# A change to a kernel

A Trainium2 kernel in raw Bass for eight cores. Each change is traced through the code before it is run; then its result is given, and at the end why.

## The inputs

From the reference program:

~~~python
D_MODEL = 2048
BATCH = 1
SEQ = 512
DEPTH = 1
CONV_WIDTH = D_MODEL // 2
CONV_K = 3
MLSTM_WIDTH = D_MODEL - CONV_WIDTH
MLSTM_HEADS = 4
MLSTM_V = MLSTM_WIDTH // MLSTM_HEADS
MLSTM_QK = MLSTM_V // 2
MLSTM_CHUNK = 64
N_GATE_COLS = 2 * 2 * MLSTM_HEADS
IN_SIZES = [CONV_WIDTH, CONV_WIDTH, CONV_WIDTH,
            MLSTM_HEADS * MLSTM_QK, MLSTM_HEADS * MLSTM_QK,
            MLSTM_WIDTH, MLSTM_WIDTH, N_GATE_COLS]
IN_COLS = sum(IN_SIZES)
PEER_HEADS = 8
N_KEYS = 128
N_EXPERTS = N_KEYS * N_KEYS
PEER_TOPK = 16
PEER_KEY_DIM = 256
PEER_BLOCK = 128
LN_EPS = 1e-5
ALPHA = (2 * DEPTH) ** 0.25
BETA = (8 * DEPTH) ** -0.25
kernel_name = 'hybrid_conv_mlstm_peer_deepnorm_adaln'
_drawn_inputs = setup_inputs
def setup_inputs(seed: int = 0) -> dict:
    key = jax.random.key(seed)
    ks = jax.random.split(key, 20)
    D = D_MODEL
    nrm = lambda k, shape, std: jax.random.normal(k, shape, jnp.float32) * std
    f_bias = jnp.linspace(3.0, 6.0, MLSTM_HEADS)
    gate_offset = jnp.tile(jnp.stack([jnp.zeros(MLSTM_HEADS), f_bias])[None], (2, 1, 1)).reshape(N_GATE_COLS)
    b_in = nrm(ks[5], (DEPTH, IN_COLS), 0.02).at[:, -N_GATE_COLS:].add(gate_offset)
    return {
        'x': nrm(ks[0], (BATCH, SEQ, D), 1.0),
        'c': nrm(ks[1], (BATCH, D), 1.0),
        'w_ada': nrm(ks[2], (DEPTH, D, 6 * D), D ** -0.5),
        'b_ada': nrm(ks[3], (DEPTH, 6 * D), 0.02),
        'w_in': nrm(ks[4], (DEPTH, D, IN_COLS), D ** -0.5),
        'b_in': b_in,
        'conv_w': nrm(ks[6], (DEPTH, CONV_K, CONV_WIDTH), CONV_K ** -0.5),
        'conv_b': nrm(ks[7], (DEPTH, CONV_WIDTH), 0.02),
        'mlstm_norm_w': 1.0 + nrm(ks[8], (DEPTH, MLSTM_WIDTH), 0.02),
        'w_out': nrm(ks[9], (DEPTH, D, D), BETA * D ** -0.5),
        'ln1_w': 1.0 + nrm(ks[10], (DEPTH, D), 0.02),
        'ln1_b': nrm(ks[11], (DEPTH, D), 0.02),
        'peer_wq': nrm(ks[12], (DEPTH, D, PEER_HEADS * PEER_KEY_DIM), D ** -0.5),
        'peer_subkeys': nrm(ks[13], (DEPTH, PEER_HEADS, 2, N_KEYS, PEER_KEY_DIM // 2), (PEER_KEY_DIM // 2) ** -0.5),
        'peer_u': nrm(ks[14], (DEPTH, N_EXPERTS, D), D ** -0.5),
        'peer_v': nrm(ks[15], (DEPTH, N_EXPERTS, D), BETA),
        'ln2_w': 1.0 + nrm(ks[16], (DEPTH, D), 0.02),
        'ln2_b': nrm(ks[17], (DEPTH, D), 0.02),
    }
def setup_inputs(seed=0):
    import zlib
    import numpy as np
    out = dict(_drawn_inputs(seed))
    spreads = {}
    factors = {'conv_b': 3.76, 'mlstm_norm_w': 6.079, 'ln2_w': 2.894, 'ln2_b': 2.826}
    for name, (base, spread) in spreads.items():
        noise = np.random.default_rng([zlib.crc32(name.encode()), seed]).standard_normal(out[name].shape)
        drawn = base * np.exp(spread * noise) if base else spread * noise
        out[name] = __import__('jax').numpy.asarray(drawn.astype(out[name].dtype))
    for name, factor in factors.items():
        out[name] = (out[name] * factor).astype(out[name].dtype)
    return out
~~~

## The kernel

This version passes the check below. Parts that the changes do not touch are left out, as marked.

~~~python
from contextlib import ExitStack
import numpy as np
import concourse.bass as bass
from concourse import mybir
ALU = mybir.AluOpType
ACT = mybir.ActivationFunctionType
F32 = mybir.dt.float32
U32 = mybir.dt.uint32
AX_X = mybir.AxisListType.X
NCORES = 8
P = 128
T, D = 512, 2048
OWN = T // NCORES
F = D // 2
HALO, UOWN = OWN + 2, OWN + 32
NT, KD = T // P, D // P
CH = 512
NC = D // CH
HEADS, DK, DV = 4, 128, 256
HT = HEADS * OWN
PH, TOPK, NK = 8, 16, 128
NE = NK * NK
LN_EPS = 1e-5
ALPHA = 2.0 ** 0.25
LOWEST = float(np.finfo(np.float32).min)
KB = 1024
SH1, SC1, G1, SH2, SC2, G2 = range(6)
GB_COL, GC_COL, HIN_COL, Q_COL, K_COL, V_COL, O_COL, GATE_COL = 0, 1024, 2048, 3072, 3584, 4096, 5120, 6144
QUERY_PAIRS = {"wqA": (0, 2), "wqB": (1, 3)}
PARTS = 4
PART_K = KD // PARTS
def chunk_loads(*chunks):
    return [(c, q) for c in chunks for q in range(PARTS)]
def pair_loads(*chunks):
    return [(c, q) for q in range(PARTS) for c in chunks]
ADA = ("sc1", "sh1", "g1", "sc2", "sh2", "g2")
ADA_V = {"sc1": SC1, "sh1": SH1, "g1": G1, "sc2": SC2, "sh2": SH2, "g2": G2}
def ada_loads(v, first=0, last=KD):
    return [(v, k) for k in range(first, last)]
def quad_loads(*chunks):
    return [(c, q) for q in range(PARTS) for c in chunks]
EARLY = 4
BUSY = 8
G2_FIRST = 8
def g1_pieces(i):
    return EARLY + i * (KD - EARLY) // (KD // 2), EARLY + (i + 1) * (KD - EARLY) // (KD // 2)
def key_loads():
    return [load for i in range(KD // 2) for load in ([("kt", i // 2)] if i % 2 == 0 else []) + ada_loads("g1", *g1_pieces(i))]
LOADS = (ada_loads("sc1") + ada_loads("sh1") + ada_loads("g1", 0, EARLY) + chunk_loads("q0") + key_loads() + ada_loads("sc2") + pair_loads("o0", "o1")
         + ada_loads("sh2") + pair_loads("v0", "v1") + quad_loads("hin0", "hin1", "gc0", "gc1") + pair_loads("gb0", "gb1")
         + pair_loads("out0", "out2") + pair_loads("out1", "out3") + pair_loads("wq0", "wq2") + pair_loads("wq1", "wq3")
         + ada_loads("g2", 0, G2_FIRST))
LOAD = {name: n for n, name in enumerate(LOADS)}
SLOTS = 14
JOINS = {0: list(range(8)), LOAD[("hin0", 0)]: [8, 9, 10, 11], LOAD[("gb0", 0)]: [12, 13]}
HOT_SLOTS = (12, 13)
def ring():
    order, slot = [], []
    for n in range(len(LOADS)):
        order = JOINS.get(n, []) + order
        slot.append(order[0])
        order = order[1:] + order[:1]
    return slot
SLOT = ring()
USE = [SLOT[:n].count(SLOT[n]) for n in range(len(LOADS))]
LAST_USE = [max(n for n in range(len(LOADS)) if SLOT[n] == s) for s in range(SLOTS)]
ENDS = {"o0": "o", "o1": "o", "hin0": "hl", "hin1": "hl", "gc0": "hl", "gc1": "hl", "v0": "hv1", "v1": "hv1", "gb0": "gb", "gb1": "gb", "out0": "outA", "out2": "outA",
        "out1": "outB", "out3": "outB", "wq0": "wqA", "wq2": "wqA", "wq1": "wqB", "wq3": "wqB"}
IN_CHUNKS = {"q0": Q_COL, "o0": O_COL, "o1": O_COL + CH, "v0": V_COL, "v1": V_COL + CH, "hin0": HIN_COL,
             "hin1": HIN_COL + CH, "gc0": GC_COL, "gc1": GC_COL + CH, "gb0": GB_COL, "gb1": GB_COL + CH}
BIASED = ["q0", "o0", "o1", "hin0", "hin1", "gc0", "gc1", "gb0", "gb1"]
JOBS = ([f"xt{k}" for k in range(KD)] + [f"halo{i}" for i in range(3)] + ["sc1", "sh1", "q0", "gates", "qt", "gsum"]
        + [f"g{i}" for i in range(KD // 2)] + ["cols", "s0", "sel", "own_m", "own_e", "s1", "den", "o"]
        + [f"pu{i}" for i in range(KD // 2)] + ["hv0", "hv1", "g1r0", "g1r1", "hin", "gc", "hl", "sc2r0", "sc2r1",
                                                "sh2r0", "sh2r1", "ln1w0", "ln1w1", "ln1b0", "ln1b1", "gb", "ct", "ht",
                                                "gbt", "yt", "outA", "outB", "fold_z1", "fold_x1", "ut0", "ut1",
                                                "wqA", "qtA", "keyA", "ln2w0", "ln2w1", "ln2b0", "ln2b1",
                                                "wqB", "qtB", "keyB"])
BANK = {name: n % 7 for n, name in enumerate(JOBS)}
GROUP, LOOK = 8, 4
BANK |= {"ids": 0, "m": 5, "base": 6, "slots": 6, "wt": 2, "g2r0": 0, "g2r1": 1, "y0": 5, "y1": 6, "fold_z2": 0}
BANK |= {f"ht{i}": 1 + i % 4 for i in range(OWN // LOOK)}
BANK |= {f"look{i}": i % 5 for i in range(OWN // LOOK)}
BANK |= {f"w{i}": (3 + i) % 5 for i in range(OWN // GROUP)}
ADA_BANK = 7
JOBS += (["ids"] + [f"ht{i}" for i in range(OWN // LOOK)] + ["m", "base"] + [f"look{i}" for i in range(OWN // LOOK)]
         + ["slots", "wt"] + [f"w{i}" for i in range(OWN // GROUP)] + ["g2r0", "g2r1", "y0", "y1", "fold_z2"])
JOB = {name: n for n, name in enumerate(JOBS)}
assert len(JOB) == len(JOBS)
BANK_USES = {name: sum(BANK[other] == BANK[name] for other in JOBS[:JOB[name]]) for name in JOBS}
PICKS = PH // 2 * TOPK
CHUNKS = PICKS
BATCH = 16
G2_AMONG, G2_LATE = 52, 12
GATHERS = []
for pick in range(PICKS):
    if pick >= G2_AMONG and pick % 2 == 0 and G2_FIRST + (pick - G2_AMONG) // 2 < G2_LATE:
        GATHERS.append(("g2", G2_FIRST + (pick - G2_AMONG) // 2))
    GATHERS.append(("u", pick))
GATHERS += [("g2", k) for k in range(G2_LATE, KD)]
CHUNK_ORDER = [sum((n >> b & 1) << 5 - b for b in range(6)) for n in range(CHUNKS)]
GATHERS += [("v", c) for c in CHUNK_ORDER]
GATHER = {name: n for n, name in enumerate(GATHERS)}
G_SLOTS = 12
AT_RANK, AT_LOOK, AT_PLACE, AT_HOT, AT_INDEX = 31, 33, 41, 43, 52
LOOK_ORDER = list(range(12, 16)) + list(range(12))
ROW_CHUNK = 8
ROUND = float(2 ** 23)
class Order:
    def __init__(self, eng, sem):
        self.eng, self.sem, self.n = eng, sem, 0
    def mark(self, ins):
        ins.then_inc(self.sem, 1)
        self.n += 1
    def settle(self):
        self.eng.wait_ge(self.sem, self.n)
    def link(self, ins):
        self.mark(ins)
        self.settle()
def build_layer():
    nc = bass.Bass("TRN2", target_bir_lowering=False)
    def dram(name, shape, dt=F32):
        return nc.dram_tensor(name, shape, dt, kind="ExternalInput").ap()
    x_nat = dram("x_nat", [P, NT, D])
    x_halo_d = dram("x_halo", [HALO, D])
    valid_d = dram("valid", [P, 1])
    first_d = dram("first", [P, 1])
    c_d = dram("c", [P, KD])
    ada_d = dram("w_ada", [6, KD, P, D])
    b_ada_d = dram("b_ada", [NC, 6, CH])
    in_d = dram("w_in", [len(IN_CHUNKS), PARTS, P, PART_K, CH])
    kt_d = dram("w_kt", [PARTS, P, HEADS, CH])
    wg_d = dram("w_gate", [P, KD, 32])
    b_own_d = dram("b_own", [len(BIASED), CH])
    b_v_d = dram("b_v", [1, HEADS * DV])
    b_k_d = dram("b_k", [DK, HEADS])
    b_gate_d = dram("b_gate", [16, 1])
    conv_w_d = dram("conv_w", [P, 3, 8])
    conv_b_d = dram("conv_b", [P, 8])
    norm_d = dram("norm_w", [HEADS * DV])
    out_w_d = dram("w_out", [NC, PARTS, P, PART_K, CH])
    wq_d = dram("w_q", [NC, PARTS, P, PART_K, CH])
    sk_d = dram("subkeys", [P, 2 * PH, NK])
    ln_d = dram("ln", [NC, 4, CH])
    pu_d = dram("peer_u", [NE, D])
    pv_d = dram("peer_v", [NE, D])
    out_d = nc.dram_tensor("out", [OWN, D], F32, kind="ExternalOutput").ap()
    with ExitStack() as ctx:
        def at(name, shape, offset, dt=F32):
            return nc.alloc_sbuf_tensor_at(name, shape, dt, offset=offset)
        def sem(name):
            return ctx.enter_context(nc.semaphore(name))
        base = (nc.sbuf_base + 31) // 32 * 32
        XN, UT, GT, PR, V = base + 64 * KB, base + 96 * KB, base + 128 * KB, base + 144 * KB, base + 152 * KB
        slot_at = [base + 8 * KB * i for i in range(8)] + [XN + 8 * KB * i for i in range(4)] + [UT, UT + 8 * KB]
        slots = [at(f"slot{s}", [P, PART_K, CH], slot_at[s]) for s in range(SLOTS)]
        slots_ada = [at(f"slot_ada{s}", [P, D], slot_at[s]) for s in range(SLOTS)]
        xn = at("xn", [P, NT, D], XN)
        u_t = at("u_t", [P, KD, T], UT)
        pu_t = at("pu_t", [P, KD, HT], UT)
        og, conv = at("og", [P, CH], UT + 16 * KB), at("conv", [P, 8, OWN], UT + 18 * KB)
        hin, ch, hl = (at(n, [P, CH], UT + (20 + 2 * i) * KB) for i, n in enumerate(("hin", "ch", "hl")))
        hl_t = at("hl_t", [P, 4, 2, 2], UT + 26 * KB)
        gb, tap = at("gb", [P, CH], UT + 28 * KB), at("tap", [P, 8, OWN], UT + 30 * KB)
        u2_t, q_tok2 = at("u2_t", [P, KD, OWN], UT + 16 * KB), at("q_tok2", [P, 2, CH], UT + 20 * KB)
        q_t2, scores = at("q_t2", [P, 2, 4, P], UT + 24 * KB), at("scores", [P, 4, 2, NK], UT + 28 * KB)
        g_t = at("g_t", [P, KD, HT], GT)
        y_t = at("y_t", [P, KD, OWN], GT)
        hm = at("hm", [P, 2, DV], GT + 8 * KB)
        ch_t = at("ch_t", [P, 8, HALO], GT + 12 * KB)
        pick_at = [GT]
        def scratch(name, shape, dt=F32):
            t = at(name, shape, pick_at[0], dt)
            n = 4
            for m in shape[1:]:
                n *= m
            pick_at[0] += (n + 31) // 32 * 32
            return t
        ws2 = scratch("ws2", [P, 2, NK])
        top_s, top_i, top_f = scratch("top_s", [P, 2, TOPK]), scratch("top_i", [P, 2, TOPK], U32), scratch("top_f", [P, 2, TOPK])
# ... lines 181 to 192 left out
        chosen, junk = at("chosen", [P, NK], GT), at("junk", [P, LOOK, NK], hot_at)
        assert pick_at[0] <= GT + 8 * KB, pick_at[0] - GT
        hot = [at(f"hot{i}", [P, BATCH, NK], a) for i, a in enumerate((PR, GT + 8 * KB, slot_at[HOT_SLOTS[0]], slot_at[HOT_SLOTS[1]]))]
        hot_t = [hot[2], hot[3]] + [at(f"hot_t{i}", [P, BATCH, NK], UT + (16 + 8 * i) * KB) for i in range(2)]
        hot_e = [at(f"hot_e{i}", [P, GROUP, NK], UT + (16 + 4 * i) * KB) for i in range(4)]
# ... lines 198 to 201 left out
        def small(name, shape, dt=F32):
            t = at(name, shape, dedupe_at[0], dt)
            n = 4
            for m in shape[1:]:
                n *= m
            dedupe_at[0] += (n + 31) // 32 * 32
            return t
        split = small("split", [P, 3, P])
        minus_id = small("minus_id", [P, 2, OWN])
        rank, e_t = small("rank", [P, NK]), small("e_t", [P, OWN])
        rank_t, minus_p, c_t, w_t = (small(n, [P, OWN]) for n in ("rank_t", "minus_p", "c_t", "w_t"))
        base_rank = small("base_rank", [P, 1])
        assert dedupe_at[0] <= V + 40 * KB
        bits = at("bits", [P, 2, OWN], cand_at, U32)
        index_f, index = at("index_f", [P, 3, CHUNKS], cand_at), at("index", [P, CHUNKS], hot_at, U32)
        p_w = at("p_w", [P, NT, 2, HT], PR)
        own_rows16 = at("own_rows16", [16, 16, OWN], PR)
        wg, gate_part = at("wg", [P, KD, 32], PR), at("gate_part", [P, T], PR + 2 * KB)
        norm_row = at("norm_row", [P, 2 * DV], PR)
        b_v = at("b_v_row", [1, HEADS * DV], PR + 4 * KB)
        sk_t = at("sk_t", [P, 2 * PH, NK], PR)
        mods = at("mods", [P, 7, CH], V)
# ... lines 224 to 226 left out
        q_tok = at("q_tok", [P, CH // 2], GT + 14 * KB)
        gate_t = at("gate_t", [HEADS, 4, T], V + 16 * KB)
        g_m, g_b = at("g_m", [HEADS, 2, T], V + 24 * KB), at("g_b", [HEADS, 2, T], V + 28 * KB)
        m_own, em_own = at("m_own", [P, 2, HT], V + 24 * KB), at("em_own", [P, 2, HT], V + 26 * KB)
        r_den, n_den = at("r_den", [P, 2, HT], V + 28 * KB), at("n_den", [P, 2, HT], V + 30 * KB)
# ... lines 232 to 239 left out
        def const(name, shape, dt=F32):
            t = at(name, shape, const_at[0], dt)
            n = 4
            for m in shape[1:]:
                n *= m
            const_at[0] += (n + 31) // 32 * 32
            return t
        ident, ones = const("ident", [P, P]), const("ones", [P, P])
        fold, fold_diff, pair = const("fold", [P, P]), const("fold_diff", [P, P]), const("pair", [P, OWN])
        mask = const("mask_sb", [P, NT, 2, OWN])
        iota, earlier = const("iota", [P, NK]), const("earlier", [P, P])
        b_own = const("b_own_sb", [len(BIASED), CH])
        u_own = const("u_own", [P, KD, UOWN])
        q_t = const("q_t", [P, HEADS, OWN])
        cols = const("cols", [P, NT, 3, 2, HEADS])
        cond, c_raw = const("cond", [P, KD]), const("c_raw", [P, KD])
        sc1_c, sh1_c = const("sc1_c", [P, KD]), const("sh1_c", [P, KD])
        conv_w, conv_b = const("conv_w_sb", [P, 3, 8]), const("conv_b_sb", [P, 8])
        first = const("first_sb", [P, 1])
        valid, b_k, b_gate = const("valid_sb", [P, 1]), const("b_k_sb", [P, HEADS]), const("b_gate_sb", [P, 1])
        stat, mv, rstd = const("stat", [P, 5, 4, 6]), const("mv", [P, 5, 2]), const("rstd", [P, 5])
        shift, folded = const("shift", [P, 5]), const("folded", [P, 3])
        assert const_at[0] <= nc.sbuf_usable_end, (const_at[0], nc.sbuf_usable_end)
        gather_after = sorted(LAST_USE[n] for n in range(SLOTS) if n not in HOT_SLOTS)
        gather_at = [slot_at[SLOT[n]] for n in gather_after]
        assert len(gather_at) == G_SLOTS
        gathered = [at(f"gathered{i}", [P, D], gather_at[i]) for i in range(G_SLOTS)]
        ps = ctx.enter_context(nc.psum_tensor("ps", [P, 8, CH], F32))
        def bank(name):
            return ps[:, BANK[name], :]
        x_in = [sem(f"x_in{n}") for n in range(NT)]
        halo_in, x_own_kept = sem("halo_in"), sem("x_own_kept")
        small_in, b_gate_in = sem("small_in"), sem("b_gate_in")
        c_in = sem("c_in")
        slot_in = [sem(f"slot_in{s}") for s in range(SLOTS)]
        slot_free = [sem(f"slot_free{s}") for s in range(SLOTS)]
        ada_done = sem("ada_done")
        mods_in = sem("mods_in")
        norm_in, bv_in, sk_in = (sem(n) for n in ("norm_in", "bv_in", "sk_in"))
        ln_kept = sem("ln_kept")
        const_made = sem("const_made")
        pool_order, dve_order, act_order = sem("pool_order"), sem("dve_order"), sem("act_order")
        job_done = sem("job_done")
        bank_free = [sem(f"bank_free{b}") for b in range(8)]
        c_sigd, cond_made = sem("c_sigd"), sem("cond_made")
        sqrt_asked, sqrt_made = sem("sqrt_asked"), sem("sqrt_made")
        norm_asked, xn_made, halo_made, xt_kept, halo_kept = (sem(n) for n in (
            "norm_asked", "xn_made", "halo_made", "xt_kept", "halo_kept"))
        row_made = sem("row_made")
        row_kept = {v: sem(f"row_kept_{v}") for v in ADA[2:]}
        mod_cols, ut_made, uo_made = sem("mod_cols"), sem("ut_made"), sem("uo_made")
        mods_clear, gate_part_kept, hot_made = sem("mods_clear"), sem("gate_part_kept"), sem("hot_made")
# ... lines 292 to 301 left out
            "u2_made", "u2_doubled", "ut2_kept", "q2_kept", "qt2_kept"))
        fold_asked = sem("fold_asked")
        sc_kept = sem("sc_kept")
        gexp_asked, gexp_made, picked = (sem(n) for n in ("gexp_asked", "gexp_made", "picked"))
        gathered_in = [sem(f"gathered_in{i}") for i in range(G_SLOTS)]
        summed, late_added = sem("summed"), sem("late_added")
        dotted = sem("dotted")
        split_made, hot1_made, hot2_made, m_added = (sem(n) for n in ("split_made", "hot1_made", "hot2_made", "m_added"))
        hot_t_kept, counted, rank_made, looked, slot_made = (sem(n) for n in (
            "hot_t_kept", "counted", "rank_made", "looked", "slot_made"))
        hot_p_made, hot_e_made, hot_e_used, index_made = (sem(n) for n in (
            "hot_p_made", "hot_e_made", "hot_e_used", "index_made"))
        acted, wgt_split, hot_w_made, w_kept = (sem(n) for n in ("acted", "wgt_split", "hot_w_made", "w_kept"))
        out_made, out_sent = sem("out_made"), sem("out_sent")
        block = ctx.enter_context(nc.Block())
        def load_src(name):
            chunk, q = name
            if chunk in ADA:
                return ada_d[ADA_V[chunk], q]
            if chunk == "kt":
                return kt_d[q]
            if chunk in IN_CHUNKS:
                return in_d[list(IN_CHUNKS).index(chunk), q]
            return (out_w_d if chunk.startswith("out") else wq_d)[int(chunk[-1]), q]
        def await_used(eng, n):
            chunk, q = LOADS[n]
            if chunk in ADA and q == KD - 1:
                eng.wait_ge(ada_done, ADA.index(chunk) + 1)
            elif chunk == "kt":
                eng.wait_ge(job_done, JOB[f"g{2 * q + 1}"] + 1)
            elif chunk not in ADA and q == PARTS - 1:
                eng.wait_ge(job_done, JOB[ENDS.get(chunk, chunk)] + 1)
            else:
                eng.wait_ge(slot_free[SLOT[n]], sum(1 for m in range(n + 1) if SLOT[m] == SLOT[n] and frees(m)))
        def frees(n):
            chunk, q = LOADS[n]
            return chunk != "kt" and q < (KD if chunk in ADA else PARTS) - 1
        @block.sync
        def _(sp):
            for n in range(NT):
                sp.dma_start(xn[:, n, :], x_nat[:, n, :]).then_inc(x_in[n], 16)
            sp.dma_start(x_halo[:, :], x_halo_d).then_inc(halo_in, 16)
            for n, name in enumerate(LOADS):
                s = SLOT[n]
                before = [m for m in range(n) if SLOT[m] == s]
                if before:
                    await_used(sp, before[-1])
                elif s >= 8:
                    sp.wait_ge(job_done, JOB["pu7" if s < 12 else "hv1"] + 1)
                dst = slots[s][:, :, :]
                sp.dma_start(dst.rearrange("p k c -> p (k c)") if name[0] in ADA else dst, load_src(name)
                             ).then_inc(slot_in[s], 16)
            for i in range(2):
                sp.wait_ge(out_made, i + 1)
                sp.dma_start(out_d[:, i * CH:(i + 1) * CH], z2[0:OWN, i * CH:(i + 1) * CH]).then_inc(out_sent, 16)
            sp.wait_ge(out_sent, 64)
        @block.gpsimd
        def _(pool):
            order = Order(pool, pool_order)
            order.mark(pool.memset(ident[:, :], 0.0))
            order.mark(pool.memset(ones[:, :], 1.0))
            order.mark(pool.memset(mods[:, :, :], 0.0))
            order.mark(pool.memset(u_own[:, :, HALO:UOWN], 0.0))
            order.mark(pool.memset(cond_pad[:, :, :], 0.0))
            order.mark(pool.memset(gate_sum[:, :], 0.0))
            order.mark(pool.memset(b_gate[:, :], 0.0))
            order.mark(pool.memset(fold[:, :], 0.0))
            order.mark(pool.memset(earlier[:, :], 0.0))
            order.settle()
            pool.sem_inc(mods_clear, 1)
            for c in range(NC):
                order.link(pool.affine_select(out=gate_sum[:, :].rearrange("p (g m) -> p g m", m=32)[:, :, 0:HEADS],
                                              in_=gate_sum[:, :].rearrange("p (g m) -> p g m", m=32)[:, :, 0:HEADS],
                                              compare_op=ALU.not_equal, fill=1.0, base=-32 * c,
                                              pattern=[[-HEADS, 4], [-1, HEADS]], channel_multiplier=1))
            order.mark(pool.affine_select(out=ident[:, :], in_=ident[:, :], compare_op=ALU.not_equal, fill=1.0,
                                          base=0, pattern=[[-1, P]], channel_multiplier=1))
# ... lines 379 to 394 left out
            for g in range(4):
                pool.dma_start(b_gate[32 * g:32 * g + HEADS, :], b_gate_d[HEADS * g:HEADS * (g + 1), :]
                               ).then_inc(b_gate_in, 16)
            waited = 0
            last_expert = pool.to_reg(NE - 1)
            for n, (table, j) in enumerate(GATHERS):
                s = n % G_SLOTS
                if n < G_SLOTS:
                    await_used(pool, gather_after[n])
                elif GATHERS[n - G_SLOTS][0] == "u":
                    pool.wait_ge(dotted, GATHERS[n - G_SLOTS][1] + 1)
                elif GATHERS[n - G_SLOTS][0] == "g2":
                    k = GATHERS[n - G_SLOTS][1]
                    pool.wait_ge(ada_done, len(ADA)) if k == KD - 1 else pool.wait_ge(late_added, k - G2_FIRST + 1)
                else:
                    pool.wait_ge(summed, CHUNK_ORDER.index(GATHERS[n - G_SLOTS][1]) + 1)
                if table == "u" and j // TOPK + 1 > waited:
                    waited = j // TOPK + 1
                    pool.wait_ge(picked, waited)
                if table == "u":
                    pool.indirect_dma_start(gathered[s][:, :], None, pu_d[:, :],
                                            bass.IndirectOffsetOnAxis(ap=expert[:, j:j + 1], axis=0)
                                            ).then_inc(gathered_in[s], 16)
                elif table == "g2":
                    pool.dma_start(gathered[s][:, :], ada_d[G2, j]).then_inc(gathered_in[s], 16)
                else:
                    if j == CHUNK_ORDER[0]:
                        pool.wait_ge(index_made, 1)
                    pool.indirect_dma_start(gathered[s][:, :], None, pv_d[:, :],
                                            bass.IndirectOffsetOnAxis(ap=index[:, j:j + 1], axis=0),
                                            bounds_check=last_expert, oob_is_err=False).then_inc(gathered_in[s], 16)
        @block.scalar
        def _(act):
            order = Order(act, act_order)
            act.dma_start(c_raw[:, :], c_d).then_inc(c_in, 16)
            for dst, src in ((wg[:, :, :], wg_d), (first[:, :], first_d), (b_own[:, :], b_own_d), (b_k[:, :], b_k_d),
                             (conv_w[:, :, :], conv_w_d), (conv_b[:, :], conv_b_d), (valid[:, :], valid_d)):
                act.dma_start(dst, src).then_inc(small_in, 16)
            act.wait_ge(mods_clear, 1)
            for c in range(NC):
                act.dma_start(mods[32 * c:32 * c + 1, 0:6, :], b_ada_d[c:c + 1]).then_inc(mods_in, 16)
                act.dma_start(mods[32 * c:32 * c + 4, 6, :], ln_d[c]).then_inc(mods_in, 16)
            def ready(name):
                act.wait_ge(job_done, JOB[name] + 1)
            def copied(name, sem_kept, dst, src, func=ACT.Copy, **more):
                ready(name)
                order.link(act.activation(dst, src, func, **more))
                act.sem_inc(bank_free[BANK[name]], 1)
                act.sem_inc(sem_kept, 1)
            def root(n, width, rows=P):
                act.wait_ge(sqrt_asked, n)
                act.activation(rstd[0:rows, 0:width], rstd[0:rows, 0:width], ACT.Sqrt).then_inc(sqrt_made, 1)
# ... lines 447 to 474 left out
            for i in range(KD // 2):
# ... lines 476 to 481 left out
                if i == 5:
                    act.wait_ge(gate_step, 2)
                    act.activation(g_b[:, :, :], g_b[:, :, :], ACT.Exp, scale=-1.0).then_inc(gate_act, 1)
            for name, dst in (("own_m", m_own), ("own_e", em_own)):
                copied(name, own_kept, dst[:, :, :], bank(name).rearrange("p (d n) -> p d n", d=2))
            act.wait_ge(d_made, 1)
            act.activation(p_w[:, :, :, :], p_w[:, :, :, :], ACT.Exp, scale=-1.0).then_inc(e_made, 1)
# ... lines 489 to 503 left out
            def kept_row(name, sem_kept, row, func=ACT.Copy, **more):
                for j in range(2):
                    copied(f"{name}{j}", sem_kept, row[:, j * CH:(j + 1) * CH], bank(f"{name}{j}"), func, **more)
# ... lines 507 to 535 left out
            for i, a in enumerate("AB"):
# ... lines 537 to 543 left out
                for h in (2 * i, 2 * i + 1):
                    act.wait_ge(gexp_asked, h + 1)
                    act.activation(gate[:, h, :], best_s[:, :], ACT.Exp, bias=neg_max[:, h:h + 1],
                                   accum_out=g_sum[:, h:h + 1]).then_inc(gexp_made, 1)
            def one_hot(dst, minus, first, n, sem_made):
                for t in range(n):
                    order.mark(act.activation(dst[:, t, :], iota[:, :], ACT.Abs, bias=minus[:, first + t:first + t + 1]))
                order.settle()
                order.link(act.activation(dst[:, :, :], dst[:, :, :], ACT.Relu, scale=-1.0, bias=1.0))
                act.sem_inc(sem_made, 1)
# ... lines 554 to 591 left out
        def _(dve):
            order = Order(dve, dve_order)
            def ready(name):
                dve.wait_ge(job_done, JOB[name] + 1)
            def root(n, width, rows=P):
                order.settle()
                dve.tensor_scalar(rstd[0:rows, 0:width], mv[0:rows, 0:width, 1], LN_EPS, None, ALU.add
                                  ).then_inc(sqrt_asked, 1)
                dve.wait_ge(sqrt_made, n)
                order.link(dve.reciprocal(rstd[0:rows, 0:width], rstd[0:rows, 0:width]))
            def ada_row(v):
                dve.wait_ge(mods_in, 16 * 2 * NC)
                dve.wait_ge(ada_done, ADA.index(v) + 1)
                row = mods[:, ADA.index(v), :]
                dve.tensor_tensor(row, ps[:, ADA_BANK, :], row, ALU.add).then_inc(row_made, 1)
            def folded_root(n, asked):
                order.settle()
                dve.sem_inc(fold_asked, 1)
                ready(asked)
                order.link(dve.tensor_copy(folded[:, :], bank(asked)[:, 0:3]))
                dve.sem_inc(bank_free[BANK[asked]], 1)
                order.link(dve.scalar_tensor_tensor(mv[:, 0, 1:2], folded[:, 2:3], folded[:, 2:3], folded[:, 1:2],
                                                    ALU.mult, ALU.add))
                root(n, 1)
            def row_stats(z, n, rows=P):
                for q in range(NC):
                    order.mark(dve.bn_stats(stat[0:rows, n, q, :], z[:, q * CH:(q + 1) * CH]))
                order.settle()
                order.mark(dve.bn_aggr(mv[0:rows, n, :], stat[0:rows, n, :, :]))
# ... lines 621 to 634 left out
            def column(name):
                return bank(name)[:, 0:KD].rearrange("p (b c) -> p c b", c=NC)
# ... lines 637 to 657 left out
            dve.tensor_tensor(q_bk[:, :].rearrange("p (h t) -> p h t", t=OWN), q_t[:, :, :],
                              b_k[:, :].unsqueeze(2).to_broadcast([P, HEADS, OWN]), ALU.mult).then_inc(qbk_made, 1)
            ready("gsum")
            for g in range(4):
# ... lines 662 to 843 left out
            def take_dot(j):
                n = GATHER[("u", j)]
                s = n % G_SLOTS
                dve.wait_ge(gathered_in[s], 16 * (n // G_SLOTS + 1))
                dve.scalar_tensor_tensor(gathered[s][:, :], gathered[s][:, :], 1.0, u2_twice[:, :], ALU.mult, ALU.mult,
                                         accum_out=dots[:, j:j + 1]).then_inc(dotted, 1)
            def rank_experts():
                ready("m")
                order.link(dve.tensor_scalar(chosen[:, :], bank("m")[:, 0:NK], 1.0, None, ALU.min))
                dve.sem_inc(bank_free[BANK["m"]], 1)
                order.link(dve.tensor_tensor_scan(rank[:, :], chosen[:, :], chosen[:, :], 0.0, ALU.add, ALU.max))
                dve.sem_inc(counted, 1)
                ready("base")
                order.link(dve.tensor_copy(base_rank[:, :], bank("base")[:, 0:1]))
                dve.sem_inc(bank_free[BANK["base"]], 1)
                order.link(dve.tensor_scalar(rank[:, :], rank[:, :], base_rank[:, 0:1], -1.0, ALU.add, ALU.add))
                dve.sem_inc(rank_made, 1)
            def look_up(n):
                g = LOOK_ORDER[n]
                ready(f"look{n}")
                if g < 12:
                    dve.wait_ge(hot1_made, OWN // BATCH + g * LOOK // BATCH + 1) if g < 8 else dve.wait_ge(
                        hot2_made, OWN // GROUP + (g - 8) * LOOK // GROUP + 1)
                for i in range(LOOK):
# ... lines 868 to 874 left out
            def place():
                r, c = (bits[:, i, :] for i in range(2))
                order.mark(dve.scalar_tensor_tensor(e_t[:, :], minus_id[:, 0, :], float(NK), minus_id[:, 1, :], ALU.mult, ALU.add))
                order.link(dve.tensor_copy(r, rank_t[:, :]))
                order.mark(dve.tensor_scalar(c, r, 7, None, ALU.logical_shift_right))
                order.mark(dve.tensor_scalar(r, r, P - 1, None, ALU.bitwise_and))
                order.settle()
                order.mark(dve.tensor_copy(c_t[:, :], c))
                order.mark(dve.tensor_copy(minus_p[:, :], r))
                order.settle()
                order.link(dve.tensor_scalar(minus_p[:, :], minus_p[:, :], -1.0, None, ALU.mult))
                dve.sem_inc(slot_made, 1)
            def one_of_chunks(g):
                return (iota[:, 0:CHUNKS].unsqueeze(1).to_broadcast([P, GROUP, CHUNKS]),
                        c_t[:, g * GROUP:(g + 1) * GROUP].unsqueeze(2).to_broadcast([P, GROUP, CHUNKS]))
            def hot_experts(g):
                if g >= 4:
                    dve.wait_ge(hot_e_used, g - 3)
                e = hot_e[g % 4]
                order.link(dve.tensor_tensor(e[:, :, CHUNKS:], *one_of_chunks(g), ALU.is_equal))
                order.link(dve.tensor_tensor(e[:, :, 0:CHUNKS], e[:, :, CHUNKS:],
                                             e_t[:, g * GROUP:(g + 1) * GROUP].unsqueeze(2).to_broadcast([P, GROUP, CHUNKS]),
                                             ALU.mult))
                dve.sem_inc(hot_e_made, 1)
            def compare_chunks(g):
                order.link(dve.tensor_tensor(hot_w[g % 2][:, :, :], *one_of_chunks(g), ALU.is_equal))
# ... lines 901 to 903 left out
                order.mark(dve.tensor_scalar(n, bank("slots")[:, CHUNKS:2 * CHUNKS], 1.0, None, ALU.max))
                order.mark(dve.tensor_scalar(none, bank("slots")[:, CHUNKS:2 * CHUNKS], 0.0, float(NE), ALU.is_equal, ALU.mult))
                order.settle()
                order.link(dve.reciprocal(n, n))
                order.link(dve.scalar_tensor_tensor(e, bank("slots")[:, 0:CHUNKS], -1.0, n, ALU.mult, ALU.mult))
                dve.sem_inc(bank_free[BANK["slots"]], 1)
# ... lines 910 to 929 left out
            for j in range(PICKS):
# ... lines 931 to 940 left out
                if j == AT_INDEX:
                    list_experts()
                if j >= PICKS - 3 and j < PICKS - 1:
                    compare_chunks(j - (PICKS - 3))
            dve.wait_ge(acted, 1)
# ... lines 946 to 977 left out
            for j in range(2):
                own = slice(j * CH, (j + 1) * CH)
                order.link(dve.scalar_tensor_tensor(z2[:, own], z2[:, own], folded[:, 0:1], ln2w_row[:, own],
                                                    ALU.subtract, ALU.mult))
                dve.scalar_tensor_tensor(z2[:, own], z2[:, own], rstd[:, 0:1], ln2b_row[:, own],
                                         ALU.mult, ALU.add).then_inc(out_made, 1)
        @block.tensor
        def _(pe):
            def claim(name):
                if BANK_USES[name]:
                    pe.wait_ge(bank_free[BANK[name]], BANK_USES[name])
                return bank(name)
            def finish(ins):
                ins.then_inc(job_done, 1)
            def loaded(name):
                pe.wait_ge(slot_in[SLOT[LOAD[name]]], 16 * (USE[LOAD[name]] + 1))
                return slots[SLOT[LOAD[name]]]
            def used(ins, name):
                ins.then_inc(slot_free[SLOT[LOAD[name]]], 1)
            def bias_pick(chunk, rows=OWN):
                n = BIASED.index(chunk)
                return ident[0:len(BIASED), n:n + 1].to_broadcast([len(BIASED), rows])
            def add_ada(v, first=0, last=KD):
                n = ADA.index(v)
                if first == 0 and n:
                    pe.wait_ge(row_made, n)
                for k in range(first, last):
                    w = loaded((v, k))
                    for c in range(NC):
                        mm = pe.matmul(ps[32 * c:32 * c + 32, ADA_BANK, :], cond_pad[:, k, :], w[:, c, :],
                                       start=k == 0, stop=k == KD - 1)
                    if k < KD - 1:
                        used(mm, (v, k))
                    else:
                        mm.then_inc(ada_done, 1)
            def add_late_ada(k):
                n = GATHER[("g2", k)]
                s = n % G_SLOTS
                pe.wait_ge(gathered_in[s], 16 * (n // G_SLOTS + 1))
                for c in range(NC):
                    mm = pe.matmul(ps[32 * c:32 * c + 32, ADA_BANK, :], cond_pad[:, k, :], gathered[s][:, c * CH:(c + 1) * CH],
                                   start=False, stop=k == KD - 1)
                mm.then_inc(ada_done if k == KD - 1 else late_added, 1)
            def ada_columns(v):
                pe.wait_ge(row_made, ADA.index(v) + 1)
                out = claim(v)
                for b in range(PARTS):
                    mm = pe.matmul(out[:, b * NC:(b + 1) * NC], mods[:, ADA.index(v), b * P:(b + 1) * P], ident[:, 0:P:32],
                                   start=True, stop=True)
                finish(mm)
            def spread_row(name, tile, picks):
                for j in range(2):
                    out = claim(f"{name}{j}")
                    for i in range(2):
                        mm = pe.matmul(out[i * OWN:(i + 1) * OWN, :], picks(2 * i + j), mods[:, tile, :], start=True, stop=True)
                    finish(mm)
            def spread_mod(name, v):
                pe.wait_ge(row_made, ADA.index(v) + 1)
                spread_row(name, ADA.index(v), lambda c: ident[:, 32 * c:32 * c + 1].to_broadcast([P, OWN]))
            def spread_ln(name, q):
                spread_row(name, 6, lambda c: ident[:, 32 * c + q:32 * c + q + 1].to_broadcast([P, OWN]))
            def project_quad():
# ... lines 1040 to 1045 left out
                for c in range(4):
                    pe.matmul(beside[32 * c:32 * c + 32, :], bias_pick(chunks[c], 32), b_own[:, :],
                              start=True, stop=False)
                for q in range(PARTS):
                    w = [loaded((c, q)) for c in chunks]
                    for i in range(PART_K):
                        k = q * PART_K + i
                        for c in range(4):
                            mm = pe.matmul(outs[c], own_rows(k), w[c][:, i, :], start=False, stop=k == KD - 1)
                            if k == KD - 1 and c % 2:
                                finish(mm)
                        mm = [pe.matmul(beside[32 * c:32 * c + 32, :], u_own[:, k, OWN:UOWN], w[c][:, i, :],
                                        start=False, stop=k == KD - 1) for c in range(4)]
                    if q < PARTS - 1:
                        for c in range(4):
                            used(mm[c], (chunks[c], q))
                finish(mm[3])
            def project_pair(name, chunks, rows, bias=False, parts=(0, PARTS)):
                out = bank(name) if parts[0] else claim(name)
                outs = out[0:OWN, :], out[OWN:P, :]
                if bias and not parts[0]:
                    for i in range(2):
                        pe.matmul(outs[i], bias_pick(chunks[i]), b_own[:, :], start=True, stop=False)
                for q in range(*parts):
                    w = [loaded((c, q)) for c in chunks]
                    for i in range(PART_K):
                        k = q * PART_K + i
                        mm = [pe.matmul(outs[s], rows(k), w[s][:, i, :], start=not bias and k == 0, stop=k == KD - 1)
# ... lines 1074 to 1079 left out
            def transposed(name, src):
                out = claim(name)
                for b in range(4):
                    mm = pe.transpose(out[:, b * P:(b + 1) * P], src[:, b * P:(b + 1) * P], ident[:, :])
                finish(mm)
            def fold_stats(name, n):
                pe.wait_ge(fold_asked, n)
                out = claim(name)
                pe.matmul(out[:, 0:2], fold[:, :], mv[:, 0, :], start=True, stop=True)
                finish(pe.matmul(out[:, 2:3], fold_diff[:, :], mv[:, 0, 0:1], start=True, stop=True))
            def own_rows(k):
                return u_own[:, k, 0:OWN]
# ... lines 1092 to 1152 left out
            def score(n):
                out = bank(f"s{n // 2}") if n % 2 else claim(f"s{n // 2}")
                c = out[:, n % 2 * HT:(n % 2 + 1) * HT]
                pe.matmul(c, ones[:, :], q_bk[:, :], start=True, stop=False)
                for k in range(KD):
                    mm = pe.matmul(c, u_t[:, k, n * P:(n + 1) * P], g_t[:, k, :], start=False, stop=k == KD - 1)
                if n % 2:
                    finish(mm)
# ... lines 1161 to 1295 left out
            for n, g in enumerate(LOOK_ORDER):
# ... lines 1297 to 1300 left out
                finish(mm)
            out = claim("slots")[:, 0:2 * CHUNKS]
            for g in range(OWN // GROUP):
                pe.wait_ge(hot_p_made, g * GROUP // BATCH + 1)
# ... lines 1305 to 1310 left out
            finish(mm)
            for k in range(G2_FIRST, G2_LATE):
                add_late_ada(k)
            unread = claim("y1")
# ... lines 1315 to 1332 left out
            outs = [claim(f"y{c}")[i * OWN:(i + 1) * OWN, :] for i in range(2) for c in range(2)]
            for j, chunk in enumerate(CHUNK_ORDER):
                n = GATHER[("v", chunk)]
                s = n % G_SLOTS
                pe.wait_ge(gathered_in[s], 16 * (n // G_SLOTS + 1))
                for c in (0, 2, 1, 3):
                    mm = pe.matmul(outs[c], w_slot[:, chunk, :], gathered[s][:, c * CH:(c + 1) * CH],
                                   start=j == 0, stop=j == CHUNKS - 1)
                    if j == CHUNKS - 1 and c >= 2:
                        finish(mm)
                if j < CHUNKS - 1:
# ... lines 1344 to 1346 left out
            fold_stats("fold_z2", 3)
    return nc
def chunked(w, columns):
    return np.stack([w[:, c:c + CH].reshape(PARTS, PART_K, P, CH).transpose(0, 2, 1, 3) for c in columns])
def folded_order(w):
    return w.reshape(2, -1, P, w.shape[1]).transpose(1, 0, 2, 3).reshape(w.shape)
def kernel(x, c, w_ada, b_ada, w_in, b_in, conv_w, conv_b, mlstm_norm_w, w_out, ln1_w, ln1_b, peer_wq, peer_subkeys,
           peer_u, peer_v, ln2_w, ln2_b):
    from concourse.bass_utils import run_bass_kernel_spmd
    x, w_in, b_in, w_out = (np.asarray(a)[0] for a in (x, w_in, b_in, w_out))
    shared = {
        "x_nat": x.reshape(NT, P, D).transpose(1, 0, 2),
        "c": np.asarray(c)[0].reshape(KD, P).T,
        "w_ada": np.asarray(w_ada)[0].reshape(KD, P, 6, D).transpose(2, 0, 1, 3),
        "b_ada": np.asarray(b_ada)[0].reshape(6, NC, CH)[[ADA_V[v] for v in ADA]].transpose(1, 0, 2),
        "w_in": chunked(w_in, IN_CHUNKS.values()),
        "w_kt": w_in[:, K_COL:K_COL + CH].reshape(PARTS, CH, HEADS, DK).transpose(0, 3, 2, 1),
        "w_gate": np.pad(w_in[:, GATE_COL:].reshape(KD, P, 16).transpose(1, 0, 2), ((0, 0), (0, 0), (0, 16))),
        "b_own": np.stack([b_in[IN_CHUNKS[n]:IN_CHUNKS[n] + CH] for n in BIASED]),
        "b_v": b_in[None, V_COL:V_COL + HEADS * DV],
        "b_k": b_in[K_COL:K_COL + CH].reshape(HEADS, DK).T,
        "b_gate": b_in[GATE_COL:, None],
        "conv_w": np.asarray(conv_w)[0].reshape(3, 8, P).transpose(2, 0, 1),
        "conv_b": np.asarray(conv_b)[0].reshape(8, P).T,
        "norm_w": np.asarray(mlstm_norm_w)[0],
        "w_out": chunked(np.concatenate([folded_order(w_out[F:]), folded_order(w_out[:F])]), range(0, D, CH)),
        "w_q": chunked(folded_order(np.asarray(peer_wq)[0]), range(0, D, CH)),
        "subkeys": np.asarray(peer_subkeys)[0].reshape(2 * PH, NK, P).transpose(2, 0, 1),
        "ln": np.stack([np.asarray(a)[0] for a in (ln1_w, ln1_b, ln2_w, ln2_b)]).reshape(4, NC, CH).transpose(1, 0, 2),
        "peer_u": np.asarray(peer_u)[0], "peer_v": np.asarray(peer_v)[0],
    }
    shared = {name: np.ascontiguousarray(a) for name, a in shared.items()}
    maps = []
    for core in range(NCORES):
        own = np.arange(core * OWN, (core + 1) * OWN)
        near = np.concatenate([own, [own[0] - 1, own[-1] + 1]])
        beside = np.zeros((4, 32, 1), np.float32)
        beside[:, :2, 0] = (near[OWN:] >= 0) & (near[OWN:] < T)
        maps.append(dict(
            shared, x_halo=np.ascontiguousarray(x[np.clip(near, 0, T - 1)]),
            valid=beside.reshape(P, 1), first=np.full((P, 1), own[0], np.float32)))
    r = run_bass_kernel_spmd(build_layer(), maps, core_ids=list(range(NCORES)))
    return np.concatenate([r.results[core]["out"] for core in range(NCORES)])[None]
~~~

## The check

Each version is built for the chip and then run in the instruction-level simulator with its race detector on. The run must end, and the outputs must be finite and agree with the reference within bounds. A version can fail by a data race, a semaphore race, a deadlock, NaN or inf, wrong values, a read of memory that it has not written, or a refusal by the build. The simulator fills memory that was never written with NaN and refuses most reads of bytes that still belong to an earlier tile.

## Change 1, to the kernel above

~~~diff
--- before.py
+++ after.py
@@ -87,6 +87,7 @@
          + ["slots", "wt"] + [f"w{i}" for i in range(OWN // GROUP)] + ["g2r0", "g2r1", "y0", "y1", "fold_z2"])
 JOB = {name: n for n, name in enumerate(JOBS)}
 assert len(JOB) == len(JOBS)
+assert all(n % 2 == SLOT[n] % 2 and SLOT[n - n % 2] // 2 == SLOT[n] // 2 for n in range(len(LOADS)))
 BANK_USES = {name: sum(BANK[other] == BANK[name] for other in JOBS[:JOB[name]]) for name in JOBS}
 PICKS = PH // 2 * TOPK
 CHUNKS = PICKS
@@ -126,10 +127,9 @@
     valid_d = dram("valid", [P, 1])
     first_d = dram("first", [P, 1])
     c_d = dram("c", [P, KD])
-    ada_d = dram("w_ada", [6, KD, P, D])
+    weights_d = dram("weights", [len(LOADS) // 2, P, 2 * D])
+    late_d = dram("w_ada_late", [KD - G2_FIRST, P, D])
     b_ada_d = dram("b_ada", [NC, 6, CH])
-    in_d = dram("w_in", [len(IN_CHUNKS), PARTS, P, PART_K, CH])
-    kt_d = dram("w_kt", [PARTS, P, HEADS, CH])
     wg_d = dram("w_gate", [P, KD, 32])
     b_own_d = dram("b_own", [len(BIASED), CH])
     b_v_d = dram("b_v", [1, HEADS * DV])
@@ -138,8 +138,6 @@
     conv_w_d = dram("conv_w", [P, 3, 8])
     conv_b_d = dram("conv_b", [P, 8])
     norm_d = dram("norm_w", [HEADS * DV])
-    out_w_d = dram("w_out", [NC, PARTS, P, PART_K, CH])
-    wq_d = dram("w_q", [NC, PARTS, P, PART_K, CH])
     sk_d = dram("subkeys", [P, 2 * PH, NK])
     ln_d = dram("ln", [NC, 4, CH])
     pu_d = dram("peer_u", [NE, D])
@@ -153,8 +151,8 @@
         base = (nc.sbuf_base + 31) // 32 * 32
         XN, UT, GT, PR, V = base + 64 * KB, base + 96 * KB, base + 128 * KB, base + 144 * KB, base + 152 * KB
         slot_at = [base + 8 * KB * i for i in range(8)] + [XN + 8 * KB * i for i in range(4)] + [UT, UT + 8 * KB]
-        slots = [at(f"slot{s}", [P, PART_K, CH], slot_at[s]) for s in range(SLOTS)]
-        slots_ada = [at(f"slot_ada{s}", [P, D], slot_at[s]) for s in range(SLOTS)]
+        slot_pairs = [at(f"slot_pair{i}", [P, 2, PART_K, CH], slot_at[2 * i]) for i in range(SLOTS // 2)]
+        slots = [slot_pairs[s // 2][:, s % 2, :, :] for s in range(SLOTS)]
         xn = at("xn", [P, NT, D], XN)
         u_t = at("u_t", [P, KD, T], UT)
         pu_t = at("pu_t", [P, KD, HT], UT)
@@ -271,7 +269,7 @@
         halo_in, x_own_kept = sem("halo_in"), sem("x_own_kept")
         small_in, b_gate_in = sem("small_in"), sem("b_gate_in")
         c_in = sem("c_in")
-        slot_in = [sem(f"slot_in{s}") for s in range(SLOTS)]
+        pair_in = [sem(f"pair_in{i}") for i in range(SLOTS // 2)]
         slot_free = [sem(f"slot_free{s}") for s in range(SLOTS)]
         ada_done = sem("ada_done")
         mods_in = sem("mods_in")
@@ -314,15 +312,6 @@
         acted, wgt_split, hot_w_made, w_kept = (sem(n) for n in ("acted", "wgt_split", "hot_w_made", "w_kept"))
         out_made, out_sent = sem("out_made"), sem("out_sent")
         block = ctx.enter_context(nc.Block())
-        def load_src(name):
-            chunk, q = name
-            if chunk in ADA:
-                return ada_d[ADA_V[chunk], q]
-            if chunk == "kt":
-                return kt_d[q]
-            if chunk in IN_CHUNKS:
-                return in_d[list(IN_CHUNKS).index(chunk), q]
-            return (out_w_d if chunk.startswith("out") else wq_d)[int(chunk[-1]), q]
         def await_used(eng, n):
             chunk, q = LOADS[n]
             if chunk in ADA and q == KD - 1:
@@ -341,16 +330,15 @@
             for n in range(NT):
                 sp.dma_start(xn[:, n, :], x_nat[:, n, :]).then_inc(x_in[n], 16)
             sp.dma_start(x_halo[:, :], x_halo_d).then_inc(halo_in, 16)
-            for n, name in enumerate(LOADS):
+            for n in range(0, len(LOADS), 2):
                 s = SLOT[n]
-                before = [m for m in range(n) if SLOT[m] == s]
-                if before:
-                    await_used(sp, before[-1])
-                elif s >= 8:
+                for slot in (s, s + 1):
+                    last = [m for m in range(n) if SLOT[m] == slot]
+                    if last:
+                        await_used(sp, last[-1])
+                if s >= 8 and not last:
                     sp.wait_ge(job_done, JOB["pu7" if s < 12 else "hv1"] + 1)
-                dst = slots[s][:, :, :]
-                sp.dma_start(dst.rearrange("p k c -> p (k c)") if name[0] in ADA else dst, load_src(name)
-                             ).then_inc(slot_in[s], 16)
+                sp.dma_start(slot_pairs[s // 2][:, :, :, :].rearrange("p i k c -> p (i k c)"), weights_d[n // 2]).then_inc(pair_in[s // 2], 16)
             for i in range(2):
                 sp.wait_ge(out_made, i + 1)
                 sp.dma_start(out_d[:, i * CH:(i + 1) * CH], z2[0:OWN, i * CH:(i + 1) * CH]).then_inc(out_sent, 16)
@@ -416,7 +404,7 @@
                                             bass.IndirectOffsetOnAxis(ap=expert[:, j:j + 1], axis=0)
                                             ).then_inc(gathered_in[s], 16)
                 elif table == "g2":
-                    pool.dma_start(gathered[s][:, :], ada_d[G2, j]).then_inc(gathered_in[s], 16)
+                    pool.dma_start(gathered[s][:, :], late_d[j - G2_FIRST]).then_inc(gathered_in[s], 16)
                 else:
                     if j == CHUNK_ORDER[0]:
                         pool.wait_ge(index_made, 1)
@@ -990,7 +978,7 @@
             def finish(ins):
                 ins.then_inc(job_done, 1)
             def loaded(name):
-                pe.wait_ge(slot_in[SLOT[LOAD[name]]], 16 * (USE[LOAD[name]] + 1))
+                pe.wait_ge(pair_in[SLOT[LOAD[name]] // 2], 16 * (USE[LOAD[name]] + 1))
                 return slots[SLOT[LOAD[name]]]
             def used(ins, name):
                 ins.then_inc(slot_free[SLOT[LOAD[name]]], 1)
@@ -1375,6 +1363,17 @@
         "ln": np.stack([np.asarray(a)[0] for a in (ln1_w, ln1_b, ln2_w, ln2_b)]).reshape(4, NC, CH).transpose(1, 0, 2),
         "peer_u": np.asarray(peer_u)[0], "peer_v": np.asarray(peer_v)[0],
     }
+    w_ada, w_in, w_kt, w_out, w_q = (shared.pop(name) for name in ("w_ada", "w_in", "w_kt", "w_out", "w_q"))
+    shared["w_ada_late"] = w_ada[G2, G2_FIRST:]
+    def load(chunk, q):
+        if chunk in ADA:
+            return w_ada[ADA_V[chunk], q]
+        if chunk == "kt":
+            return w_kt[q].reshape(P, D)
+        if chunk in IN_CHUNKS:
+            return w_in[list(IN_CHUNKS).index(chunk), q].reshape(P, D)
+        return (w_out if chunk.startswith("out") else w_q)[int(chunk[-1]), q].reshape(P, D)
+    shared["weights"] = np.stack([load(*name) for name in LOADS]).reshape(len(LOADS) // 2, 2, P, D).transpose(0, 2, 1, 3).reshape(len(LOADS) // 2, P, 2 * D)
     shared = {name: np.ascontiguousarray(a) for name, a in shared.items()}
     maps = []
     for core in range(NCORES):
~~~

### Trace

1. The diff, hunk by hunk:
- A new assert on `SLOT` parity and pairing.
- DRAM inputs `w_ada`, `w_in`, `w_kt`, `w_out` and `w_q` are replaced by `weights` [84, P, 4096] and `w_ada_late` [8, P, 2048].
- `slots` become views of seven `slot_pairs` [P, 2, 4, 512]; `slots_ada` goes.
- `slot_in[14]` becomes `pair_in[7]`; `load_src` goes.
- The SP loop steps by 2, with one DMA per pair.
- Pool's g2 gather reads `late_d[j - G2_FIRST]`.
- `loaded` waits on `pair_in`.
- The host packs the new arrays.

2. Does the assert hold, and is the count even? sc1 is 0-15, sh1 16-31, g1 0-3 32-35, q0 36-39, key loads 40-55 (4 kt + 12 g1), sc2 56-71, o 72-79, sh2 80-95, v 96-103, hin/gc 104-119, gb 120-127, out 128-143, wq 144-159, g2 160-167. The total is 168, giving 84 pairs. For n < 104 the slot is n % 8. At 104 the order is back at 0 and 8-11 go in front: 104-107 take 8-11, 108-115 take 0-7, 116-119 take 8-11. At 120 slots 12, 13 go in front: 120→12, 121→13, 122-129→0-7, 130-133→8-11, then a cycle of 14. Every join is even in length and falls at an even n, so even n gets an even slot and n+1 the next one. The assert passes, and `SLOT` is defined above it.

3. Are paired slots adjacent in bytes? A slot is 4·512·4 = 8 KB. `slot_at[2i]` and `slot_at[2i+1]` are 8 KB apart for 0-7, for 8-11 (`XN + 8 * KB * i`) and for `UT, UT + 8 * KB`. `slot_pairs[s // 2][:, s % 2, :, :]` is therefore the old address and shape [P, 4, 512]; `w[:, c, :]` slices it as before. No space is added.

4. DMA shapes. The destination rearranges to [P, 4096], contiguous, 16 KB per partition. The source `weights_d[n // 2]` is [P, 4096]. Both have 128 partitions outermost, the dtypes are equal, and the queue is SP. Legal.

5. Host contents. `np.stack(...)` is (168, 128, 2048); reshape (84, 2, P, D), transpose (0,2,1,3), reshape (84, P, 4096) puts load 2i in the first 2048 columns and 2i+1 in the second, matching `p (i k c)`. Sources: `w_ada[ADA_V[chunk], q]` is [P, D]; `w_kt[q]` is (128, 4, 512) reshaped to (128, 2048), HEADS being PART_K; `w_in`, `w_out` and `w_q` pieces are (128, 4, 512). These are the selections of the removed `load_src`. The names `w_ada`, `w_in` and `w_out` are rebound only after the dict has used the old ones. The pops remove exactly the inputs no longer declared. Values agree.

6. Late g2: `w_ada[G2, G2_FIRST:]` has 8 rows; j runs 8..15, so the index is 0..7. In bounds, same data as `ada_d[G2, j]`.

7. Semaphore values. `USE` is equal within a pair, since both slots were always filled together. Load 0: USE 0, wait 16. Load 48: slot 0, USE 6, wait 112, and pair 0 has then had seven DMAs. Load 105: slot 9, USE 0, wait 16 on `pair_in[4]`. Load 167: slot 3, same count as 166. Could a later DMA on the same `pair_in` fill an earlier wait? The next DMA of a pair is issued only after both `await_used` calls, each fired by a matmul that follows the wait of its member. So only one DMA per pair semaphore is in flight, which heeds the Trainium skill's DMA page on two transfers sharing a semaphore.

8. SP's waits by hand. n=0..6: `last` is empty and s < 8, no wait. n=8: awaits loads 0 and 1 on `slot_free[0]`, `slot_free[1]`. n=14: load 14 by `slot_free[6]`, and 7 likewise for its slot; correcting that, the predecessors of pair (14, 15) are loads 6 and 7, both by `slot_free`. n=22: predecessors 14 and 15, the latter by `ada_done` 1. n=48: kt0 by job g1, 41 by `slot_free[1]`. n=104: `last` empty, s = 8, waits for pu7. n=120: s = 12, waits for hv1. n=166: loads 152, 153. The test `s >= 8 and not last` uses the list of slot s+1, which is empty exactly when that of s is. Each overwrite of both halves is ordered after both readers.

9. Does the coarser wait deadlock? The new edge is that load n waits for use of the predecessor of n+1, which is n−7 in the ring of 8 and further back later. A cycle needs PE to want load n before using that one. Tight cases:
- Pair (40,41) needs 32 and 33; both belong to g1 0-3, and kt0 already waited for 32.
- (46,47) now needs job q0 before g1 8; `JOBS` puts q0 before g0.
- (48,49) needs job g1 and load 41; kt2 is first wanted for g4.
- (52,53) needs g3 and load 45; kt3 is for g6.
- (60,61) needs g7 and load 53, wanted for sc2, whose adds wait on g1's row (`row_made`).
- (102,103) needs `ada_done` 5 before v0's last piece, which is wanted with v1's last piece, already so held.
- From 104 on, predecessors come as matching halves of a quad or pair: (130,131) both wait for hl, (164,165) both for wqA.

The PE call sites between are partly left out, as are parts of project_pair and project_quad; `BANK_USES` and `job_done` fix the job order, and distances of 7 or more leave no printed cycle.

10. Gathers. `gather_after` is unchanged: 154-161 and 164-167. Could a pair DMA still be writing slot s+1 after Pool gathers into s? Use of load n implies `pair_in` reached its full count, so both halves have landed. Both members of a pair have their last use in the same pair, so no later pair DMA overwrites a gathered row. Hot slots 12, 13 end at 162, 163; their writers still follow those uses through unchanged waits, partly unseen.

11. Leftover names: printed code has no remaining `slot_in`, `load_src`, `ada_d`, `in_d`, `kt_d` or `slots_ada`. `loaded` is the only printed reader of the load semaphore.

12. Weighing: no fault found. The riskiest new access is the pair DMA overwriting slot s+1 along with s; `for slot in (s, s + 1)` with `await_used(sp, last[-1])` closes it. The remaining risk is a PE order in the omitted lines that uses a load's neighbour late. The forecast is a pass.

Verdict before the run: it passes the check (chance of passing: 92 in 100).

### Result

The version passed the check. It also gave the right result on a Trainium2 chip.

## Why change 1 passed

A near version read memory that it had not written, or went out of bounds:

~~~text
RuntimeError: Attempt to read data for sbuf tensor slot0_43 (id: 6) accessed memory that's potentially conflicting with
  - slot_pair0_57 (line 148, 
~~~

From that version to this one:

~~~diff
--- before.py
+++ after.py
@@ -152,7 +152,6 @@
         XN, UT, GT, PR, V = base + 64 * KB, base + 96 * KB, base + 128 * KB, base + 144 * KB, base + 152 * KB
         slot_at = [base + 8 * KB * i for i in range(8)] + [XN + 8 * KB * i for i in range(4)] + [UT, UT + 8 * KB]
-        slots = [at(f"slot{s}", [P, PART_K, CH], slot_at[s]) for s in range(SLOTS)]
-        slot_pairs = [at(f"slot_pair{i}", [P, 2 * D], slot_at[2 * i]) for i in range(SLOTS // 2)]
-        slots_ada = [at(f"slot_ada{s}", [P, D], slot_at[s]) for s in range(SLOTS)]
+        slot_pairs = [at(f"slot_pair{i}", [P, 2, PART_K, CH], slot_at[2 * i]) for i in range(SLOTS // 2)]
+        slots = [slot_pairs[s // 2][:, s % 2, :, :] for s in range(SLOTS)]
         xn = at("xn", [P, NT, D], XN)
         u_t = at("u_t", [P, KD, T], UT)
@@ -340,5 +339,5 @@
                 if s >= 8 and not last:
                     sp.wait_ge(job_done, JOB["pu7" if s < 12 else "hv1"] + 1)
-                sp.dma_start(slot_pairs[s // 2][:, :], weights_d[n // 2]).then_inc(pair_in[s // 2], 16)
+                sp.dma_start(slot_pairs[s // 2][:, :, :, :].rearrange("p i k c -> p (i k c)"), weights_d[n // 2]).then_inc(pair_in[s // 2], 16)
             for i in range(2):
                 sp.wait_ge(out_made, i + 1)
~~~

The likeliest break was the name under which the matrix engine reads the weights. One DMA now writes both slots of a pair, through `slot_pairs[s // 2]`, while `loaded` returns `slots[...]`. The line `slots = [slot_pairs[s // 2][:, s % 2, :, :] for s in range(SLOTS)]` makes each slot a view of the tensor that the DMA writes.

The near version allocated `slot{s}` and `slot_pair{i}` separately with `at`, over the same bytes. It wrote `slot_pair0` and read `slot0`. Its message names both: a read of `slot0_43` touches memory "potentially conflicting with" `slot_pair0_57`. The deciding rule, that the simulator refuses most reads of bytes last written under another allocation, comes from the check's text and this message. Addresses were equal in both versions, so a chip would likely have read the right bytes there (not run).

Ordering holds too. `for slot in (s, s + 1)` awaits the last use of both halves. Only one DMA per `pair_in` is therefore in flight, as the Trainium skill's "DMA: Bandwidth & Descriptors" asks where DMAs share a semaphore. The new assert guarantees that each even load and its successor sit in adjacent slots.

The trace in hindsight. The forecast was right. Step 8 decided the ordering; its slip at n=14 is corrected within the step. Recounted: 168 loads, 84 pairs, load 48 waits for 112, loads 166 and 167 follow 152 and 153.

Step 3 quoted the view but used it only to show equal addresses and shapes. That held in the near version as well, so the reason that separates the two versions, one allocation for writer and reader, was not stated. Step 12 named the overwrite of slot s+1 as the riskiest access instead.

Steps 9 and 10 rested partly on left-out matrix-engine lines. The pass settles their open doubts: no deadlock from the coarser waits, and no unordered write to the hot slots in the simulator.

To carry over. When several loads are merged into one DMA over a wider buffer, check that readers take views of the very tensor the DMA writes, not a second allocation at the same address, and that the DMA waits for the last reader of every part it overwrites.
